# A change to a kernel

A Trainium2 kernel in raw Bass. Each change is traced through the code before it is run; then its result is given, and at the end why.

## The inputs

From the reference program:

~~~python
D_MODEL = 1024
BATCH = 1
SEQ = 256
DEPTH = 2
HEAD_DIM = 64
NSA_HEADS = 4
DIFF_HEADS = 4
FOX_HEADS = 8
NSA_WIDTH = NSA_HEADS * HEAD_DIM
DIFF_WIDTH = DIFF_HEADS * HEAD_DIM
FOX_WIDTH = FOX_HEADS * HEAD_DIM
MIX_WIDTH = NSA_WIDTH + DIFF_WIDTH + FOX_WIDTH
NSA_KV_HEADS = 1
NSA_GROUP = NSA_HEADS // NSA_KV_HEADS
NSA_BRANCHES = 3
CMP_BLOCK = 32
CMP_STRIDE = 16
CMP_HIDDEN = 256
SLC_BLOCK = 64
SLC_TOPK = 16
WINDOW = 512
DIFF_QK_DIM = HEAD_DIM // 2
DIFF_V_DIM = HEAD_DIM
D_FF = 2752
PLE_DIM = 256
ROPE_THETA = 10000.0
QUERY_BLOCK = 128
SLC_QUERY_BLOCK = 32
LN_EPS = 1e-5
NEG_BIG = -1e30
DEEPNORM_ALPHA = (2.0 * DEPTH) ** 0.25
DEEPNORM_BETA = (8.0 * DEPTH) ** -0.25
IN_SPLITS = (
    NSA_WIDTH,
    6 * NSA_KV_HEADS * HEAD_DIM,
    NSA_BRANCHES * NSA_HEADS,
    2 * DIFF_HEADS * DIFF_QK_DIM,
    2 * DIFF_HEADS * DIFF_QK_DIM,
    DIFF_HEADS * DIFF_V_DIM,
    FOX_WIDTH, FOX_WIDTH, FOX_WIDTH,
    FOX_HEADS,
)
IN_COLS = sum(IN_SPLITS)
N_MOD = 9
def setup_inputs(seed=0):
    out = dict(first_inputs(seed))
    for name, value in second_inputs(seed + 1).items():
        if name != "x":
            out[name + "_2"] = value
    return out
def setup_inputs(seed=0):
    import zlib
    import numpy as np
    out = dict(_drawn_inputs(seed))
    spreads = {}
    factors = {'fox_b_f': 51.448,
     'nsa_pos_k': 200.0,
     'nsa_pos_v': 200.0,
     'nsa_phi_k1': 28.798,
     'nsa_phi_k2': 28.361,
     'diff_lambda': 5.678,
     'diff_subln_g': 176.418,
     'ple_b_gate': 22.853,
     'conv_pw1_b_2': 8.0,
     'conv_dw_b_2': 6.09,
     'conv_ln_g_2': 3.005,
     'conv_ln_b_2': 8.0,
     'conv_pw2_b_2': 5.129,
     'attn_sink_2': 8.0,
     'nsa_phi_v1': 3.256,
     'nsa_phi_v2': 2.95}
    for name, (base, spread) in spreads.items():
        noise = np.random.default_rng([zlib.crc32(name.encode()), seed]).standard_normal(out[name].shape)
        drawn = base * np.exp(spread * noise) if base else spread * noise
        out[name] = __import__('jax').numpy.asarray(drawn.astype(out[name].dtype))
    for name, factor in factors.items():
        out[name] = (out[name] * factor).astype(out[name].dtype)
    return out
~~~

## The kernel

This version passes the check below. Parts that the changes do not touch are left out, as marked.

~~~python
import math
from contextlib import ExitStack
import numpy as np
import concourse.bass as bass
from concourse import mybir
P = 128
D = 1024
KT = D // P
S = 256
ST = S // P
DEPTH = 2
FF = 2816
FT = FF // P
Q = 512
RING = 11
STEPS = 11
LOOPS = FT // STEPS
AHEAD = 8
GROUPS = 18
NEG = -1e30
ALPHA = (2.0 * DEPTH) ** 0.25
CMP_BLOCK, CMP_STRIDE = 32, 16
NC = (S - CMP_BLOCK) // CMP_STRIDE + 1
HID = 256
# ... lines 25 to 30 stand in the diff
F32 = mybir.dt.float32
F32R = mybir.dt.float32r
ALU = mybir.AluOpType
ACT = mybir.ActivationFunctionType
AX = mybir.AxisListType
(T_CMP, T_KSLC, T_KWIN, T_FORGET, T_NQ, T_DQ, T_DK, T_FQ, T_FK) = (0, 1, 2, 3, 4, 6, 8, 10, 14)
PROJ_SCALE = [1.0, 1.0, 64 ** -0.5, 32 ** -0.5, 1.0, 64 ** -0.5, 64 ** -0.5, 1.0, 1.0]
V_SLC, V_WIN, V_DIFF, V_FOX, V_ALL = 0, 64, 128, 384, 896
def columns():
    widths = [("ident", P), ("swap64", P), ("swap32", P), ("swapax", P), ("mean", P), ("row_sel", 2), ("low", P), ("high", P),
              ("nsa_cos", S), ("nsa_sin", S), ("diff_cos", S), ("diff_sin", S), ("ax_cos", S), ("ax_sin", S),
              ("cmp_add", ST * NC), ("cmp_mul", ST * NC), ("kc_cos", NC), ("kc_sin", NC),
# ... lines 43 to 53 left out
def lay_constants(inp):
    place, width = columns()
    c = np.zeros((P, width), np.float32)
    def put(name, a, rows=slice(0, P)):
        s, w = place[name]
        c[rows, s:s + w] = a
# ... lines 60 to 86 left out
    seen = (ends[None, None, :] <= np.arange(S).reshape(ST, P).T[:, :, None])
# ... lines 88 to 117 left out
def stream():
    def ffn(key):
        for t in range(FT):
            if t % STEPS == 0:
                yield ("up", key, t, 8, False)
            elif t % STEPS > 1:
# ... lines 124 to 128 left out
    fills = [("ada", l, g, 8, True) for l in range(DEPTH) for g in range(GROUPS)][::-1]
    for l in range(DEPTH):
        yield from ffn(("ffn1", l))
        yield fills.pop()
# ... lines 133 to 140 left out
        yield fills.pop()
        yield from (("rows", ("w_out", l), t, 2, False) for t in range(KT - 2))
        yield ("rows", ("w_out", l), KT - 2, 4, False)
        yield fills.pop()
        yield from ffn(("ffn2", l))
        yield fills.pop()
# ... lines 147 to 150 left out
        if l == DEPTH - 1:
            yield fills.pop()
    for l in range(DEPTH):
        yield fills.pop()
        yield from ffn(("ffn1_2", l))
        yield fills.pop()
        if l == 0:
            for t in range(KT):
                for a in range(2):
                    yield ("up_half", ("conv", 0), (t, a), 2, False)
                    yield fills.pop()
            yield fills.pop()
            yield fills.pop()
            yield ("tile", ("pw2", 0), 0, 4, False)
            yield from (("tile", ("pw2", 0), t, 2, False) for t in range(2, KT))
            yield fills.pop()
        else:
# ... lines 168 to 170 left out
            for _ in range(LATE_FILLS):
                yield fills.pop()
            yield fills.pop()
            yield from tiles(("wo", 0), KT)
        yield from ffn(("ffn2_2", l))
    assert not fills
def raw_quarters():
    return [raw for _, _, _, n, raw in stream() for _ in range(n)]
def lay_weights(inp):
# ... lines 180 to 226 left out
    items = list(stream())
# ... lines 228 to 235 left out
    for kind, key, t, n, _ in items:
# ... lines 237 to 239 left out
        elif kind == "up_half":
# ... lines 241 to 243 left out
        elif kind in ("down", "rows"):
            w = once(kind, key, lambda: by_k(down(key) if kind == "down" else matrix(key)))
            parts = [w[:, i, a * Q:a * Q + Q] for a in range(2) for i in range(t, t + n // 2)]
        elif kind == "tile":
            w = once("tile", key, lambda: by_k(matrix(key)))
            parts = [w[:, 4 * a:4 * a + 4, i * P:i * P + P].reshape(P, -1) for a in range(2) for i in range(t, t + n // 2)]
        elif kind == "values":
            parts = [once("values", key, lambda: by_k(matrix(key)))[:, :, 2 * t * P:2 * t * P + 2 * P].reshape(P, -1)]
        elif kind == "ada":
            parts = [once("ada", key, lambda: by_k(inp["ada_w_2"][key]))[:, :, t * Q:t * Q + Q].reshape(P, -1)]
        elif kind == "phi":
            parts = [np.concatenate([inp[m][key].reshape(CMP_BLOCK, 64, HID).transpose(1, 0, 2)
                                     for m in ("nsa_phi_k1", "nsa_phi_v1")], axis=0).reshape(P, -1)[:, t * n * Q:(t + 1) * n * Q]]
        elif kind == "phi2":
            k2, v2 = by_k(inp["nsa_phi_k2"][key]), by_k(inp["nsa_phi_v2"][key])
            parts = [np.concatenate([k2, k2], axis=2).reshape(P, -1), np.zeros((P, Q - 2 * P), np.float32), v2.reshape(P, -1)]
        elif kind == "ple_p":
# ... lines 261 to 280 left out
    def __call__(self, sem, n=1):
# ... lines 282 to 285 left out
def build(nc, weights, consts, norms, x_in, tokens_in, ctx_in, out, n_quarters):
# ... lines 287 to 289 left out
    with ExitStack() as stack:
        def sb(name, shape, dt=F32):
            return stack.enter_context(nc.sbuf_tensor(name, shape, dt))
        def sem(name):
            return stack.enter_context(nc.semaphore(name))
# ... lines 295 to 309 left out
        mods = sb("mods", [P, NMOD, KT, 2])
# ... lines 311 to 358 left out
        square = hidden
# ... lines 360 to 367 left out
        def c(name, rows=slice(0, P)):
            s, w = place[name]
            return cst[rows, s:s + w]
# ... lines 371 to 384 left out
        normed_by_act = sem("normed_by_act")
        normed_by_dve = sem("normed_by_dve")
        x_turned = sem("x_turned")
        quarter_done = sem("quarter_done")
        high_ready = sem("high_ready")
        low_ready = sem("low_ready")
        silu_ready = sem("silu_ready")
        hidden_ready = sem("hidden_ready")
        h_high = sem("h_high")
        h_low = sem("h_low")
        z_ready = sem("z_ready")
        stat_ready = sem("stat_ready")
# ... lines 397 to 402 stand in the diff
        scaled_ready = sem("scaled_ready")
        norm_ready = sem("norm_ready")
        shifted = sem("shifted")
        in_ready = sem("in_ready")
        sig_ready = sem("sig_ready")
        res_ready = sem("res_ready")
        dve_step = sem("dve_step")
        act_step = sem("act_step")
        stored = sem("stored")
        result_ready = sem("result_ready")
        proj_ready = sem("proj_ready")
# ... lines 414 to 499 left out
        def fills_before(l, n):
            return GROUPS * l + 6 * n + (4 if (n, l) != (2, 1) else 6)
        def has_fill(n, l):
            return (n, l) != (2, 1)
# ... lines 504 to 522 left out
        def pieces(T):
            return [(k, h, cols) for k in range(KT) for h, cols in enumerate(halves(T))]
# ... lines 525 to 560 left out
        def _(sp):
            def load(n, source):
                sp.dma_start(raw[:, n, :], source).then_inc(landed[n], 16)
            def slot_free(q, lap=None):
                before = q - RING
                if RAW[before]:
                    sp.wait_ge(quarter_done, before + 1 + RING)
                else:
                    n = sum(not a for a in RAW[:before + 1])
# ... lines 570 to 591 left out
        class PE:
            def __init__(self, pe):
# ... lines 594 to 596 left out
                self.fills = 0
                self.turns = 0
# ... lines 599 to 619 left out
            def quarter(self, lap=None):
                q, lo = self.q, self.split + 1
                assert not RAW[q]
# ... lines 623 to 626 left out
            def raw_quarter(self):
                q = self.q
                assert RAW[q]
# ... lines 630 to 634 left out
            def group(self, outs, T, lap=None, coming=None, halves=(0, 1)):
                for a in halves:
                    quarters = []
                    for i in range(4):
                        k = 4 * a + i
                        for n, (o, first) in enumerate(outs):
# ... lines 641 to 655 left out
            def ffn(self, T, rms=False):
# ... lines 657 to 687 left out
                        self.done(m)
                for _ in range(2):
                    pe.wait_ge(h_low, self.seen(h_low))
                for a in range(2):
                    two = [self.quarter(), self.quarter()]
                    for i in range(4):
                        d = 4 * a + i
                        for n, (h, lo) in enumerate(two):
                            w = (h[:, i * P:i * P + P], lo[:, i * P:i * P + P])
                            hs = split_at(FT - 2 + n, T)
                            m = self.mm3(y_tile(T, d), w, hs, False, n == 1, skip_group_check=True)
                            if i == 3:
# ... lines 700 to 706 stand in the diff
                    h, lo = lhs(f)
                    return self.mm3(ps[:, 4 + 2 * t + a, :], (h[:, rows], lo[:, rows]), w, first, last, skip_group_check=True)
                for f in range(n - 2):
                    ready(f)
                    for a in range(2):
                        w = self.quarter()
                        for t in range(ST):
                            m = product(t, a, f, w, f == 0, False)
                        self.done(m)
                ready(n - 2)
                ready(n - 1)
                w = [[self.quarter() for _ in range(2)] for _ in range(2)]
# ... lines 719 to 731 left out
            def power(self, T, bank, k):
                n = T // 4
                for j in range(4):
                    m = self.mm(ps[32 * j:32 * j + 32, bank, 0:n], c("mean")[:, 0:32], square[:, k, j * n:j * n + n], k == 0, k == KT - 1,
                                skip_group_check=True)
                if k == KT - 1:
                    m.then_inc(stat_ready, 1)
            def power_of(self, T, k):
                self.pe.wait_ge(sq_ready, self.seen(sq_ready))
                self.power(T, 0, k)
            def spread(self, T, bank):
                n = T // 4
                self.pe.wait_ge(recip_ready, self.seen(recip_ready))
                for part in range(2):
                    for half in range(2):
                        rows = slice(32 * (2 * half + part), 32 * (2 * half + part) + 32)
                        self.mm(ps[:, bank + half, part * n:part * n + n], c("mean", rows), std[rows, 0:n], True, True).then_inc(rstd_ready, 1)
# ... lines 749 to 757 stand in the diff
                if self.turns:
                    self.pe.wait_ge(cols_taken, self.turns)
                self.turns += 1
                self.pe.wait_ge(rows_taken, self.turns)
                for i in range(4):
                    m = self.mm(ps[:, bank, 2 * i:2 * i + 2], row_buf[:, i * P:i * P + P], c("row_sel"), True, True)
                m.then_inc(rows_turned, 1)
# ... lines 765 to 778 stand in the diff
                    self.mm(ps[:, bank, :], r(ident_r[:]), r(low_r[:].unsqueeze(1).broadcast_to([P, 4, P])), True, True, skip_group_check=True)
            def fills_out(self):
                if self.fills:
                    self.pe.wait_ge(rows_taken, self.fills)
                if self.turns:
                    self.pe.wait_ge(cols_taken, self.turns)
            def post_norm(self, scale, eps, g, b):
                pe, seen = self.pe, self.seen
                def turn(t, k):
                    at = k % 2 * S + t * P
                    return nc.tensor.transpose(ps[:, 4 + k // 2, at:at + P], tokens_block(t, k), c("ident"))
                self.fill(2, 3)
                pe.wait_ge(z_ready, seen(z_ready, 4))
                pe.wait_ge(normed_by_act, seen(normed_by_act))
                for k in range(KT):
                    turn(0, k)
                pe.wait_ge(normed_by_dve, seen(normed_by_dve))
                for k in range(KT):
                    if k == 4:
                        pe.wait_ge(normed_by_act, seen(normed_by_act))
                    m = turn(1, k)
                    if k % 2 == 1:
# ... lines 801 to 818 stand in the diff
                self.group([(ps[:, d, 0:S], True) for d in range(4)], S, coming=coming)
                w = [self.raw_quarter() for _ in range(4)]
                p = self.raw_quarter()
                for k in range(2):
                    for a in range(2):
                        for i in range(4):
                            d = 4 * a + i
                            m = self.mm(y_tile(S, d), w[2 * k + a][:, i * P:i * P + P], p[:, k * S:k * S + S], k == 0 and d % 2 == 0, k == 1,
                                        skip_group_check=True)
                        m.then_inc(quarter_done, 2 if k and a else 1)
                for d in range(4, KT):
                    self.pe.wait_ge(sig_ready, self.seen.now(sig_ready) + d - 3)
# ... lines 831 to 835 left out
            def mixer(self, l):
# ... lines 837 to 945 left out
                def scores(first):
# ... lines 947 to 953 left out
                    for m in range(2):
                        for n, (a, b) in enumerate(((high_at, high_at), (low_at, high_at), (high_at, low_at))):
                            for j in pair:
                                qt, kt, p0, wd, _, _ = JOBS[j][1][m]
                                rows = slice(p0, p0 + wd)
                                self.mm(ps[:, score_bank(j), m * S:m * S + kw], r(a(qt)[rows, 0, own]), r(b(kt)[rows, 0, 0:kw]),
                                        m == 0 and n == 0, False, skip_group_check=True)
                    for j in pair:
                        for m in range(2):
                            p0, wd, _, fh = JOBS[j][1][m][2:]
                            rows = slice(p0, p0 + wd)
                            if fh is not None:
                                self.mm(ps[:, score_bank(j), m * S:m * S + kw], r(pick_r[rows, fh:fh + 1].broadcast_to([64, P])), r(forget_r[rows, 0:kw]),
# ... lines 967 to 971 left out
                def blocks(j):
                    t, maps, _, _ = JOBS[j]
                    return [(m, kb, m * S + kb * P, v) for m, (_, _, _, _, v, _) in enumerate(maps) for kb in range(t + 1)]
                self.jobs(len(JOBS), 2, scores, blocks, lambda j, kb, v: val[:, kb, v:v + 64], lambda j: JOBS[j][0] + 1)
                pe.wait_ge(out_taken, seen.now(out_taken))
                self.stream(10)
# ... lines 978 to 981 left out
            def values(self, o, rows):
                for a in range(4):
                    h, lo = self.quarter()
                    for t in rows:
                        for i in range(2):
                            k = 2 * a + i
                            at = 256 * (t - rows[0])
# ... lines 989 to 991 left out
            def jobs(self, n, maps, scores, blocks, v_of, kbs):
                pe, seen = self.pe, self.seen
                e0, p0, o0 = seen.now(exp_done), seen.now(probs_t_ready), seen.now(out_taken)
                for j in range(n + 3):
# ... lines 996 to 999 left out
                    if 2 <= j <= n + 1:
# ... lines 1001 to 1004 left out
                        for i, (m, kb, at, v) in enumerate(blocks(a)):
                            o = nc.tensor.transpose(ps[:, 3 + a % 2, i * P:i * P + P], probs[:, a % 3, at:at + P], c("ident"))
                        o.then_inc(turned, 1)
                    if j >= 3:
# ... lines 1009 to 1012 left out
                        for i, (m, kb, at, v) in enumerate(blocks(a)):
                            o = self.mm(ps[:, 5 + a % 2, m * P:m * P + P], probs_t[:, a % 2, i * P:i * P + P],
                                        v_of(a, kb, v).unsqueeze(1).broadcast_to([P, 2, 64]), kb == 0, kb == kbs(a) - 1)
                        o.then_inc(out_ready, 1)
                seen(exp_done, maps * n), seen(probs_t_ready, n), seen(out_taken, n)
            def turn_heads(self):
                pe, seen = self.pe, self.seen
                pe.wait_ge(heads_whole, seen(heads_whole))
                for t in range(ST):
                    for b in range(2):
                        for i in range(4):
                            o = nc.tensor.transpose(ps[:, 2 * t + b, i * P:i * P + P], heads[:, t, (4 * b + i) * P:(4 * b + i) * P + P], c("ident"))
                        o.then_inc(heads_turned, 1)
                pe.wait_ge(in_ready, seen(in_ready, 4))
# ... lines 1027 to 1033 stand in the diff
                pe, seen = self.pe, self.seen
                coming = self.coming_input(512)
                for n in range(KT):
                    if n >= 2:
                        pe.wait_ge(conv_taken, seen.now(conv_taken) + n - 1)
                    for a in range(2):
                        self.group([(ps[:, 2 * (n % 2) + g, :], True) for g in range(2)], 512, coming=coming if n == 0 else None, halves=(a,))
                        self.fill(6, 7)
                seen(conv_taken, KT)
                self.fill(6, 7)
                self.fill(6, 7)
                for k in range(KT):
                    self.stat(512, 0, z_ready, conv_out, k)
                self.stream(12, 2)
                for k in range(KT):
                    if k % 2 == 0:
                        pe.wait_ge(sq_ready, seen(sq_ready))
                    self.power(512, 1, k)
                self.stream(6, 2)
                self.spread(512, 4)
                self.stream(14, 2)
                coming = self.coming_input(S)
                self.fills_out()
# ... lines 1057 to 1063 stand in the diff
                seen(in_ready, 2 * KT)
                self.group([(ps[:, 0, 0:S], True), (ps[:, 0, S:512], False)], S, coming=[i0 + 2 * k + 1 for k in range(KT)])
                pe.wait_ge(in_ready, seen.now(in_ready))
                for n in range(2, 10):
                    o = ps[:, n // 2, n % 2 * S:n % 2 * S + S] if n < 8 else ps[:, 4 + n % 2, :]
                    self.tile(o, S if n < 8 else 512)
                self.fills_out()
                for a in range(4):
                    h, lo = self.quarter()
                    for t in range(4):
                        for i in range(2):
                            k = 2 * a + i
# ... lines 1076 to 1089 left out
                def scores(first):
                    pair = (first, first + 1)
                    for n, (a, b) in enumerate(((zh, zh), (zl, zh), (zh, zl))):
                        for j in pair:
                            t, p, g, i = JOBS2[j]
                            rows = slice(64 * i, 64 * i + 64)
                            at = S * (4 * p + g) + t * P
                            self.mm(ps[:, score_bank(j), :], r(flat(a)[rows, at:at + P]), r(flat(b)[rows, 2048 + 512 * p:2048 + 512 * p + 512]),
                                    n == 0, False, skip_group_check=True)
                    for j in pair:
                        t = JOBS2[j][0]
                        self.mm(ps[:, score_bank(j), P:2 * P] if t == 0 else ps[:, score_bank(j), 0:P], r(ident_r[:]), r((low_r if t == 0 else high_r)[:]),
                                False, True, skip_group_check=True).then_inc(score_ready, 1)
                def v_of(j, kb, v):
                    t, p, g, i = JOBS2[j]
                    return v_at[:, kb, 64 * (2 * p + i):64 * (2 * p + i) + 64]
                self.jobs(len(JOBS2), 1, scores, lambda j: [(0, kb, kb * P, None) for kb in range(4)], v_of, lambda j: 4)
                self.fill(7, 4)
                self.turn_heads()
# ... lines 1109 to 1116 stand in the diff
            stages(PE(pe))
        class Act:
            def __init__(self, act):
                self.act, self.seen = act, Seen()
                self.by_tile = False
                self.q = 0
                self.s = 0
                self.n = 0
                self.fills = 0
                self.taken = 0
            def f(self, out, in_, func, **kw):
                return nc.scalar.activation(out, in_, func, **kw)
# ... lines 1129 to 1141 left out
            def ahead(self, n=0):
                while self.s < self.q + n + AHEAD:
                    self.high()
# ... lines 1145 to 1168 left out
            def ffn(self, T, rms=False):
# ... lines 1170 to 1172 left out
                self.take_rows()
# ... lines 1174 to 1195 left out
            def take_rows(self):
                if self.taken == self.fills:
                    return
                self.act.wait_ge(quarter_done, self.rows_at + RING)
                if self.taken:
                    self.act.wait_ge(rows_turned, self.taken)
                self.taken += 1
                self.f(row_buf[:], ps[:, self.rows_bank, :], ACT.Copy).then_inc(rows_taken, 1)
            def fill(self, rows=4, cols=6):
                self.take_rows()
                self.q += KT
                self.rows_at, self.rows_bank = self.q, rows
                self.fills += 1
            def root_first(self):
                self.f(spare[:], c("eps")[:, 0:1], ACT.Sqrt)
            def roots_of(self, T, bank):
                self.f(std[:, 0:T // 4], ps[:, bank, 0:T // 4], ACT.Sqrt, bias=c("eps")[:, 4:5], scale=1.0 / D).then_inc(std_ready, 1)
            def scaled(self, T, func, bias, splits):
# ... lines 1214 to 1219 stand in the diff
            def post_norm(self, scale, eps, g, b):
                act, seen = self.act, self.seen
                self.root_first()
                self.fill(2, 3)
                for t in range(ST):
                    act.wait_ge(moments_ready, seen(moments_ready))
                    self.f(root[:, t:t + 1], mean_var[:, t, 1:2], ACT.Sqrt, bias=c("eps")[:, eps:eps + 1]).then_inc(std_ready, 1)
                    act.wait_ge(unit_ready, seen(unit_ready))
                    own = tokens(t) if t == 0 else tokens(t, 2, 2)
                    self.f(own, own, ACT.Identity, bias=unit[:, t, 1:2], scale=unit[:, t, 0:1]).then_inc(normed_by_act, 1)
                for k in range(KT):
                    act.wait_ge(shifted, seen(shifted))
                    self.f(r(zh[:, k, 0:S]), x[:, k, 0:S], ACT.Copy).then_inc(norm_ready, 1)
                    if k < 2:
                        self.ahead(2 * k - 6)
                    if k == 2:
                        self.take_rows()
                    if k in (3, 5, 7):
                        self.ahead(k // 2 - 4)
                seen(in_ready, KT)
            def pre_norm(self, T, n, l):
                act, seen = self.act, self.seen
# ... lines 1242 to 1247 stand in the diff
                    if (n, l) != (0, 0) or k % 2 == 0:
                        act.wait_ge(res_ready, seen(res_ready, T // S if (n, l) != (0, 0) else 1))
                    self.f(square[:, k, 0:T], x[:, k, 0:T], ACT.Square).then_inc(sq_ready, 1)
                if self.by_tile:
                    self.q += 2 * KT
                    self.by_tile = False
                if has_fill(n, l):
                    self.fill(6, 7)
                elif self.taken < fills_before(l, n):
                    self.take_rows()
                self.ahead(-7 if T == 512 else -5)
# ... lines 1259 to 1269 stand in the diff
                self.take_rows()
                for d in range(KT):
                    if d < 4:
                        self.act.wait_ge(quarter_done, self.q + 5 + d + RING)
                        if d == 3:
                            self.q += 13
                            self.ahead(2)
                    else:
                        self.used(2)
                    self.f(square[:, d, 0:S], ps[:, d % 4, d // 4 * S:d // 4 * S + S], ACT.Sigmoid,
                           bias=c(f"ple_b{l}")[:, d:d + 1]).then_inc(sig_ready, 1)
                if l == DEPTH - 1:
                    self.fill()
            def mixer(self, l):
                act, seen = self.act, self.seen
                self.ahead(4)
                self.take_rows()
# ... lines 1287 to 1354 left out
                self.take_rows()
# ... lines 1356 to 1392 left out
            def conv(self):
# ... lines 1394 to 1407 left out
                for n in range(1, KT):
                    act.wait_ge(conv_taken, seen.now(conv_taken) + n + 1)
                    for t in range(SIDES[n]):
# ... lines 1411 to 1415 left out
                        if n == KT - 1:
                            if t in (2, 7):
                                self.fill(6, 7)
                            if t == 11:
                                self.take_rows()
# ... lines 1421 to 1426 left out
                        if t == 5:
                            self.take_rows()
# ... lines 1429 to 1438 left out
                for k in range(0, KT, 2):
                    act.wait_ge(dev_ready, seen(dev_ready))
                    self.f(square[:, k:k + 2, :], conv_out[:, k:k + 2, :], ACT.Square).then_inc(sq_ready, 1)
# ... lines 1442 to 1450 left out
            def attention(self):
# ... lines 1452 to 1472 left out
                self.take_rows()
# ... lines 1474 to 1481 left out
                self.take_rows()
                self.turn_heads()
                self.by_tile = True
            def finish(self):
                act, seen = self.act, self.seen
                self.root_first()
                for k in range(KT):
                    act.wait_ge(res_ready, seen(res_ready))
                    self.f(square[:, k, 0:S], x[:, k, 0:S], ACT.Square).then_inc(sq_ready, 1)
# ... lines 1491 to 1495 left out
        class Dve:
            def __init__(self, dve):
# ... lines 1498 to 1503 left out
                self.fills = 0
                self.taken = 0
# ... lines 1506 to 1526 left out
            def ahead(self, n=0):
                while self.s < self.q + n + AHEAD:
                    self.low()
# ... lines 1530 to 1577 left out
            def y_wait(self, T, d):
                if self.by_tile and self.paired and d < 2:
                    self.used(1 if d else 3)
                elif self.by_tile:
                    self.used(2 if T == 512 else 4)
                elif d % 4 == 3:
# ... lines 1584 to 1586 left out
            def take_cols(self, bank):
                if self.taken == self.fills:
                    return
                g = self.taken % GROUPS
                self.taken += 1
                self.dve.wait_ge(rows_turned, self.taken)
                nc.vector.tensor_copy(mods_raw[:].rearrange("p a k c -> p (a k c)")[:, 8 * g:8 * g + 8], ps[:, bank, 0:8]).then_inc(cols_taken, 1)
                if g % 2 == 1:
                    self.dve.wait_ge(cols_taken, self.taken)
                    self.modulation((self.taken - 1) // GROUPS, g // 2)
            def fill(self, rows=4, cols=6):
                self.take_cols(cols)
                self.q += KT
                self.fills += 1
            def filled(self):
                self.q += KT
                self.fills += 1
            def modulation(self, l, at):
                b = c(f"ada_b{l}")[:, at * KT:at * KT + KT].unsqueeze(2).broadcast_to([P, KT, 2])
                i = self.tt(mods[:, at], mods_raw[:, at], b, ALU.add)
                if at % 3 == 1:
                    self.link(i)
                    gn = c(f"norm_g{l}")[:, at // 3 * KT:at // 3 * KT + KT].unsqueeze(2).broadcast_to([P, KT, 2])
                    i = self.stt(mod_a[:, at // 3], mods[:, at], 1.0, gn, ALU.add, ALU.mult)
                elif at in (2, 8):
                    self.link(i)
                    i = self.ts(mods[:, at], mods[:, at], 0.5, None, ALU.mult)
                i.then_inc(mods_ready, 1)
            def tokens_wait(self):
                if self.norms == 0:
                    self.dve.wait_ge(tokens_landed, 16)
                elif self.norms % 3 == 0:
# ... lines 1619 to 1621 left out
            def post_norm(self, scale, eps, g, b):
                v, seen = self.dve, self.seen
                end = self.q + RING
                pending = self.taken < self.fills
# ... lines 1626 to 1628 left out
                def moments_of(t, a):
# ... lines 1630 to 1635 left out
                    self.stt(z, z, scale, y, ALU.mult, ALU.add).then_inc(z_ready, 1)
# ... lines 1637 to 1653 left out
                for m in range(KT + 1):
                    if m < KT:
                        if m % 2 == 0:
                            v.wait_ge(x_turned, seen(x_turned))
                        self.ts(x[:, m, 0:S], turned_x(m), g[:, m:m + 1], b[:, m:m + 1], ALU.mult, ALU.add).then_inc(shifted, 1)
                    if m >= 1:
# ... lines 1660 to 1665 left out
                        if k == 2 and pending:
                            self.take_cols(3)
                        if k in (3, 5, 7):
                            self.ahead(k // 2 - 4)
                self.ahead()
            def recip_of(self, T):
                self.dve.wait_ge(std_ready, self.seen(std_ready))
                nc.vector.reciprocal(std[:, 0:T // 4], std[:, 0:T // 4]).then_inc(recip_ready, 1)
            def pre_norm(self, T, n, l):
                v, seen = self.dve, self.seen
                if (n, l) == (0, 0):
                    v.wait_ge(ctx_landed, 16)
# ... lines 1678 to 1688 stand in the diff
                rstd = ps[:, 4:6, 0:T // 2]
                items = pieces(T)
                per = T // S
                for m in range(len(items) + 1):
                    if m < len(items):
                        k, h, cols = items[m]
                        if T == 512:
                            self.stt(wide[:, k, cols], x[:, k, cols], mod_a[:, n, k, h:h + 1], rstd[:, h], ALU.mult, ALU.mult).then_inc(scaled_ready, 1)
                        else:
                            self.stt(in_halves(wide[:, k, cols]), in_halves(x[:, k, cols]), mod_a[:, n, k, h:h + 1], rstd, ALU.mult, ALU.mult).then_inc(scaled_ready, 1)
                    if m >= 1:
                        k, h, cols = items[m - 1]
# ... lines 1701 to 1707 stand in the diff
                    self.take_cols(7)
                self.ahead()
            def ple(self, l):
                v, seen = self.dve, self.seen
                self.ahead()
                projected = self.q + 13 + RING
                for n in range(4):
                    self.ahead(4)
                    self.q += 9 if n == 1 else 4
                    v.wait_ge(sig_ready, seen(sig_ready, 2))
                    if n == 0:
                        v.wait_ge(quarter_done, projected)
                    self.link(self.tt(square[:, 2 * n:2 * n + 2, 0:S], square[:, 2 * n:2 * n + 2, 0:S], y_bank(n), ALU.mult))
                    self.tt(x[:, 2 * n:2 * n + 2, 0:S], x[:, 2 * n:2 * n + 2, 0:S], square[:, 2 * n:2 * n + 2, 0:S], ALU.add).then_inc(res_ready, 1)
# ... lines 1722 to 1724 left out
            def rotate(self, x2, bank, name):
# ... lines 1726 to 1731 left out
                self.tt(x2, x2, t, ALU.add).then_inc(rope_ready, 1)
                v.wait_ge(rope_ready, seen(rope_ready))
            def mixer(self, l):
# ... lines 1735 to 1739 left out
                nc.vector.tensor_reduce(lam_s[:, 0:2], lam_t[:].rearrange("p (a b) -> p a b", a=2), AX.X, ALU.add).then_inc(lam_in, 1)
# ... lines 1741 to 1755 left out
                for half in range(2):
                    rows = slice(64 * half, 64 * half + 64)
                    a = raw[rows, :]
                    window = bass.AP(a.tensor, a.offset, [list(a.ap[0]), [1, CMP_BLOCK], [CMP_STRIDE, NC]])
                    pos = c(f"pos{l}", rows).unsqueeze(2).broadcast_to([64, CMP_BLOCK, NC])
                    self.tt(block_kv[rows, :, NC * half:NC * half + NC], window, pos, ALU.add).then_inc(blocks_ready, 1)
                self.used(4)
                v.wait_ge(proj_ready, pr0 + 2)
                self.link(self.ts(fl[:, 3, :], proj[0:8, T_FORGET, :], c(f"fox_b{l}", slice(0, 8)), None, ALU.add))
# ... lines 1765 to 1773 left out
                nc.vector.tensor_tensor_scan(forget, fl[:, 3, :], fl[:, 3, :], 0.0, ALU.add, ALU.bypass).then_inc(forget_ready, 1)
                v.wait_ge(lam_act, seen(lam_act))
                self.link(self.stt(lam_s[:, 2:3], lam_s[:, 1:2], -lam_init, lam_s[:, 0:1], ALU.add, ALU.subtract))
# ... lines 1777 to 1803 left out
                self.tt(kc[:], kc[:], kc_t[:], ALU.add).then_inc(kc_ready, 1)
# ... lines 1805 to 1807 left out
                add = c("cmp_add").rearrange("p (t c) -> p t c", t=ST).unsqueeze(2).broadcast_to([P, ST, 2, NC])
                for i in range(2):
                    src = ps[:, 4 + i, 0:64].rearrange("p (t s c) -> p t s c", t=ST, s=2)[:, :, :, 0:NC]
                    self.link(self.tt(sc[:, :, i:4:2, 0:NC], src, add, ALU.add))
# ... lines 1812 to 1815 left out
                self.link(nc.vector.tensor_reduce(cmp_s[:], s3, AX.X, ALU.add))
# ... lines 1817 to 1844 left out
                def take(j, b):
# ... lines 1846 to 1859 left out
                    else:
# ... lines 1861 to 1863 left out
                        self.link(self.tt(dst, dst, half, ALU.add))
# ... lines 1865 to 1873 left out
                nc.vector.tensor_reduce(rms[:].rearrange("p (t h) -> p t h", t=ST), sq, AX.X, ALU.add).then_inc(rms_in, 1)
# ... lines 1875 to 1886 left out
            def turn_heads(self):
                v, seen = self.dve, self.seen
                for t in range(ST):
                    for b in range(2):
                        v.wait_ge(heads_ready, seen(heads_ready))
                        rows = slice(t * P, t * P + P)
                        self.tt(r(zl[:, 4 * b:4 * b + 4, rows]), ps[:, 2 * t + b, :].rearrange("p (k q) -> p k q", k=4),
                                zh[:, 4 * b:4 * b + 4, rows], ALU.subtract).then_inc(in_ready, 1)
# ... lines 1895 to 1911 left out
            def residual(self, T, g):
                v, seen = self.dve, self.seen
                assert self.taken >= GROUPS * (self.residuals // 3) + 2 * g + 2
                self.residuals += 1
                for k, h, cols in pieces(T):
                    if h == 0 and (T == 512 or k % 2 == 0):
                        self.y_wait(T, k if T == 512 else k + 1)
                    self.stt(x[:, k, cols], y_tile(T, k)[:, cols], mods[:, g, k, h:h + 1], x[:, k, cols], ALU.mult, ALU.add).then_inc(res_ready, 1)
                v.wait_ge(res_ready, seen(res_ready, KT * T // S))
            def conv(self):
# ... lines 1922 to 1927 left out
                def gate(n):
                    v.wait_ge(sig_ready, seen(sig_ready))
                    self.stt(conv_in[:, n, :, PAD:PAD + S], ps[:, 2 * (n % 2), :].rearrange("p (a s) -> p a s", a=2), c("pw1_b")[:, n:n + 1],
                             gated[:, n % 2, :].rearrange("p (a s) -> p a s", a=2), ALU.add, ALU.mult).then_inc(conv_taken, 1)
# ... lines 1932 to 1946 left out
                for n in range(KT):
# ... lines 1948 to 1950 left out
                    if n == 0:
                        self.link(self.ts(acc, conv_in[:, n, :, 0:S], w[:, n, 0:1], c("conv_b")[:, n:n + 1], ALU.mult, ALU.add))
# ... lines 1953 to 1955 left out
                    for t in range(first, TAPS):
                        last = t == TAPS - 1
                        i = self.stt(part if last else acc, conv_in[:, n, :, t:t + S], w[:, n, t:t + 1], part if n and t == first else acc, ALU.mult, ALU.add)
# ... lines 1959 to 1969 left out
                        if n >= KT - 2 and t == TAPS - 4 or n == 0 and t in (3, PAD - 1, 17, 24, TAPS - 1) or 0 < n < KT - 2 and t in (first + 6, TAPS - 4):
                            self.take_cols(7)
# ... lines 1972 to 1990 left out
                self.link(self.tt(cmp_s[:], c("pw2_b"), mods[:, 5, :, 0], ALU.mult))
                self.link(self.tt(cmp_m[:], c("pw2_b"), mods[:, 5, :, 1], ALU.mult))
                for k, h, cols in pieces(512):
                    i = self.ts(x[:, k, cols], x[:, k, cols], (cmp_s, cmp_m)[h][:, k:k + 1], None, ALU.add)
                self.link(i)
                self.by_tile = self.paired = True
            def low_by_pool(self, n):
                for q in range(self.q, self.q + n):
                    assert not RAW[q] and q >= self.s - n
# ... lines 2000 to 2002 left out
            def attention(self):
# ... lines 2004 to 2026 left out
                def take(j, b):
# ... lines 2028 to 2030 left out
                    self.link(self.tt(sums[:, j, 0:1], sums[:, j, 0:1], sink_e[:, j:j + 1], ALU.add))
# ... lines 2032 to 2047 left out
        def _(dve):
            stages(Dve(dve))
        @block.gpsimd
        def _(pool):
            pool.dma_start(x[:, :, S:512], tokens_in).then_inc(tokens_landed, 16)
            first = 0
            for kind, key, _, n, _ in stream():
                if key == ("conv", 0):
                    break
                first += n
            starts = [first + (2 + KT) * h for h in range(2 * KT)]
            def low_of(n, i):
# ... lines 2060 to 2065 stand in the diff
                pool.wait_ge(norm_gb_landed, 16 * (m + 1))
                for t in range(ST):
                    nc.gpsimd.tensor_tensor(tokens(t), tokens(t), norm_gb[:, 0], ALU.mult).then_inc(pool_step, 1)
                for t in range(ST):
                    pool.wait_ge(pool_step, ST * m + t + 1)
                    i = nc.gpsimd.tensor_tensor(tokens(t), tokens(t), norm_gb[:, 1], ALU.add)
# ... lines 2072 to 2077 stand in the diff
            for i in range(2):
                low_of(2, i)
            for n in range(1, KT):
                part = conv_out[:, n, :]
                for t in range(SIDES[n]):
                    at = side_before[n] + t
                    pool.wait_ge(side_product, at + 1)
                    if at:
                        pool.wait_ge(side_added, at)
                    if t == 0:
                        nc.gpsimd.tensor_scalar(part, side[:, at % 4, :], c("conv_b")[:, n:n + 1], None, ALU.add).then_inc(side_added, 1)
                    else:
                        nc.gpsimd.tensor_tensor(part, part, side[:, at % 4, :], ALU.add).then_inc(side_added, 1)
                    if t in (1, 2) and n < KT - 1:
                        low_of(n + 1, 1 + t)
# ... lines 2093 to 2098 stand in the diff
def kernel(**inputs):
    import concourse.bacc as bacc
    from concourse.bass_utils import run_bass_kernel_spmd
    inp = {k: np.asarray(v) for k, v in inputs.items()}
    weights = lay_weights(inp)
    n_quarters = weights.shape[0]
    arrays = {
        "weights": weights,
        "consts": lay_constants(inp),
        "norms": lay_norms(inp),
        "x_in": lay_rows(inp["x"]),
        "tokens_in": lay_tokens(inp["x"]),
# ... lines 2111 to 2119 left out
~~~

## The check

Each version is built for the chip and then run in the instruction-level simulator with its race detector on. The run must end, and the outputs must be finite and agree with the reference within bounds. A version can fail by a data race, a semaphore race, a deadlock, NaN or inf, wrong values, a read of memory that it has not written, or a refusal by the build. The simulator fills memory that was never written with NaN and refuses most reads of bytes that still belong to an earlier tile. The race detector takes semaphore waits and drains, with what follows from them, as order. Queue order serves between TensorE's matmuls and transposes, except in the row-tile case below; on another engine it does not order a compute instruction's write after an earlier compute instruction's read, whatever the distance. It also counts as data races, when nothing orders them, two engines on one PSUM bank and 32-partition quadrant, reads included; two matmuls from different row tiles of one tiling mode into one bank and quadrant; and two Pool instructions in which different Q7 cores both read or both write the same 16 partitions, the cores being counted from each operand's start partition. A wait on an engine's compute instruction covers its earlier compute instructions. Most reads of SBUF or PSUM bytes last written under another tensor's name are refused, padding included.

## Change 1, to the kernel above

~~~diff
--- before.py
+++ after.py
@@ -25,6 +25,7 @@
 TAPS = 31
 SIDES = (0, 7, 9, 9, 9, 9, 9, 13)
 LATE_FILLS = 3
+SUMMED = 6
 PAD = (TAPS - 1) // 2
 NMOD = 9
 PITCH = 32
@@ -397,6 +398,7 @@
         y_ready = sem("y_ready")
         dev_ready = sem("dev_ready")
         sq_ready = sem("sq_ready")
+        power_summed = sem("power_summed")
         std_ready = sem("std_ready")
         recip_ready = sem("recip_ready")
         rstd_ready = sem("rstd_ready")
@@ -700,7 +702,6 @@
                                 self.done(m)
                         if i < 3 and (T == 512 or d % 2 == 1):
                             m.then_inc(y_ready, 1)
-                        self.follow(T, d)
             def rows_product(self, n, lhs, ready):
                 def product(t, a, f, w, first, last):
                     rows = slice(t * P, t * P + P)
@@ -749,9 +750,14 @@
                     if part == 0:
                         self.pe.wait_ge(rstd_ready, self.seen.now(rstd_ready) + 2)
                 self.seen(rstd_ready, 4)
-            def follow(self, T, d):
-                if d >= 2:
-                    self.power_of(T, d - 2)
+            def summed_power(self, T, early=False):
+                self.seen(sq_ready, SUMMED)
+                self.pe.wait_ge(power_summed, self.seen(power_summed, SUMMED - 1))
+                self.power(T, 0, 0)
+                if early:
+                    self.turn_rows(2)
+                for k in range(SUMMED, KT):
+                    self.power_of(T, k)
             def turn_rows(self, bank):
                 if self.turns == self.fills:
                     return
@@ -765,14 +771,14 @@
             def fill(self, rows=4, cols=6):
                 self.turn_rows(cols)
                 self.fill_rows(rows)
-            def fill_rows(self, rows):
+            def fill_rows(self, rows, ks=range(KT)):
                 if self.fills == 0:
                     self.pe.wait_ge(cs_ready, 1)
-                for k in range(KT):
+                for k in ks:
                     w = self.raw_quarter()
                     strip = slice(32 * (k % 4), 32 * (k % 4) + 32)
                     self.done(self.mm(ps[strip, rows, :], cs[:, k, :], w, k < 4, k >= 4))
-                self.fills += 1
+                self.fills += KT - 1 in ks
             def stream(self, n, bank=5):
                 self.pe.wait_ge(masks_ready, 3)
                 for _ in range(n):
@@ -801,18 +807,26 @@
                         m.then_inc(x_turned, 1)
                 self.stream(4, 0)
             def pre_norm(self, T, n, l):
-                for k in range(KT) if (n, l) == (0, 0) else (6, 7):
-                    self.power_of(T, k)
+                early = has_fill(n, l) and self.turns < fills_before(l, n)
+                if not has_fill(n, l) and self.turns < fills_before(l, n):
+                    self.turn_rows(3)
+                if (n, l) == (0, 0):
+                    self.turn_rows(7)
+                    for k in range(KT):
+                        self.power_of(T, k)
+                else:
+                    self.summed_power(T, early)
                 if has_fill(n, l):
-                    self.turn_rows(7)
-                elif self.turns < fills_before(l, n):
-                    self.turn_rows(3)
-                assert self.turns >= fills_before(l, n)
-                self.stream(2, 1)
+                    self.fill_rows(6, range(0, 6))
+                else:
+                    self.stream(4, 1)
                 self.spread(T, 4)
                 if has_fill(n, l):
-                    self.fill_rows(6)
-                self.stream(4 if has_fill(n, l) else 12, 1)
+                    self.fill_rows(6, range(6, KT))
+                    if not early:
+                        self.turn_rows(7)
+                assert self.turns >= fills_before(l, n)
+                self.stream((4 if early else 1) if has_fill(n, l) else 12, 1)
             def ple(self, l):
                 coming = self.coming_input(S)
                 self.fills_out()
@@ -1027,7 +1041,6 @@
             def square_product(self, T, coming=None):
                 for d in range(KT):
                     self.tile(y_tile(T, d), T, coming=coming if d == 0 else None)
-                    self.follow(T, d)
             def residual(self, T, g):
                 pass
             def conv(self):
@@ -1057,7 +1070,6 @@
                 self.group([(y_tile(512, d), True) for d in range(2)], 512, coming=coming)
                 for d in range(2, KT):
                     self.tile(y_tile(512, d), 512)
-                    self.follow(512, d)
             def attention(self):
                 pe, seen = self.pe, self.seen
                 i0 = seen.now(in_ready)
@@ -1109,8 +1121,7 @@
                 self.fills_out()
                 self.square_product(S)
             def finish(self):
-                for k in (6, 7):
-                    self.power_of(S, k)
+                self.summed_power(S)
                 self.spread(S, 4)
         @block.tensor
         def _(pe):
@@ -1214,6 +1225,8 @@
                 for n, (k, h, cols) in enumerate(pieces(T)):
                     self.act.wait_ge(scaled_ready, self.seen(scaled_ready))
                     self.f(r(zh[:, k, cols]), self.src[:, k, cols], func, bias=bias(k, h)).then_inc(norm_ready, 1)
+                    if n == 1:
+                        self.take_rows()
                     if n in splits:
                         self.ahead(splits.index(n) - 4)
                 self.seen(in_ready, len(pieces(T)))
@@ -1242,6 +1255,7 @@
                 if (n, l) == (0, 0):
                     act.wait_ge(ctx_landed, 16)
                 self.root_first()
+                self.take_rows()
                 for k in range(KT):
                     if self.by_tile:
                         self.ahead(min(2 * k + 6, 2 * KT + 2))
@@ -1259,11 +1273,9 @@
                 act.wait_ge(stat_ready, seen(stat_ready))
                 self.roots_of(T, 0)
                 self.ahead(-5)
-                self.take_rows()
-                self.ahead(-4)
                 act.wait_ge(mods_ready, 9 * l + 3 * n + 1)
                 self.src = wide
-                self.scaled(T, ACT.Identity, lambda k, h: mods[:, 3 * n, k, h:h + 1], (1, 4, 7, 10) if T == 512 else (0, 2, 4, 6))
+                self.scaled(T, ACT.Identity, lambda k, h: mods[:, 3 * n, k, h:h + 1], (3, 5, 7, 10) if T == 512 else (0, 2, 4, 6))
                 self.ahead()
             def ple(self, l):
                 self.ahead()
@@ -1678,11 +1690,11 @@
                 early = self.taken < fills_before(l, n)
                 if has_fill(n, l):
                     self.filled()
+                if early:
+                    self.take_cols(2 if has_fill(n, l) else 3)
+                assert self.taken >= fills_before(l, n)
                 self.recip_of(T)
-                if early:
-                    self.take_cols(7 if has_fill(n, l) else 3)
-                assert self.taken >= fills_before(l, n)
-                self.ahead(-7 if T == 512 else -5)
+                self.ahead(-6 if T == 512 else -5)
                 v.wait_ge(mods_ready, 9 * l + 3 * n + 2)
                 v.wait_ge(rstd_ready, seen(rstd_ready, 4))
                 seen(stat_ready)
@@ -1701,7 +1713,7 @@
                         v.wait_ge(norm_ready, seen(norm_ready))
                         self.stt(r(zl[:, k, cols]), wide[:, k, cols], mods[:, 3 * n, k, h:h + 1], zh[:, k, cols], ALU.add, ALU.subtract).then_inc(in_ready, 1)
                         if k == 0 and h == per - 1:
-                            self.ahead(-4)
+                            self.ahead(-5 if T == 512 else -4)
                         if k in (1, 3, 5, 7) and h == per - 1:
                             self.ahead(k // 2 - 4)
                 if has_fill(n, l) and not early:
@@ -2060,6 +2072,12 @@
                 q = starts[2 * n + i // 2] + i % 2
                 pool.wait_ge(high_ready, sum(not a for a in RAW[:q + 1]))
                 nc.gpsimd.tensor_tensor(r(low[:, q % RING, :]), raw[:, q % RING, :], high[:, q % RING, :], ALU.subtract).then_inc(low_ready, 1)
+            def sum_squares(T, before, norms_before):
+                for k in range(1, SUMMED):
+                    pool.wait_ge(sq_ready, before + k + 1)
+                    if k > 1:
+                        pool.wait_ge(power_summed, norms_before * (SUMMED - 1) + k - 1)
+                    nc.gpsimd.tensor_tensor(square[:, 0, 0:T], square[:, 0, 0:T], square[:, k, 0:T], ALU.add).then_inc(power_summed, 1)
             for m in range(2 * DEPTH):
                 pool.wait_ge(shifted, KT * (m + m // 2 + 1))
                 pool.dma_start(norm_gb[:].rearrange("p a b c -> p (a b c)"), norms[m]).then_inc(norm_gb_landed, 16)
@@ -2072,6 +2090,7 @@
                 i.then_inc(tokens_ready, 1)
             pool.wait_ge(shifted, KT * 3 * DEPTH)
             pool.dma_start(x[:, :, S:512], ctx_in).then_inc(ctx_landed, 16)
+            sum_squares(512, KT, 0)
             pool.wait_ge(low_ready, sum(not a for a in RAW[:starts[2]]))
             for i in range(4):
                 low_of(1, i)
@@ -2093,6 +2112,9 @@
                 if n < KT - 2:
                     low_of(n + 2, 0)
                     low_of(n + 2, 1)
+            squares = 2 * KT + KT // 2
+            for m, T in enumerate((512, 512, 512, S, S)):
+                sum_squares(T, squares + KT * m, m + 1)
             pool.wait_ge(result_ready, 1)
             pool.dma_start(out, wide[:, :, 0:S]).then_inc(stored, 16)
             pool.wait_ge(stored, 16)
~~~

### Trace

1. Hunks in order.
- `SUMMED = 6` and semaphore `power_summed` are new.
- `self.follow(T, d)` goes from ffn, `square_product` and the conv tail. `summed_power` replaces it: PSUM bank 0, plus bank 2 through `turn_rows(2)`.
- `fill_rows` takes a range `ks`, and `fills` rises only when k = 7 is in it.
- PE `pre_norm` is reordered: fill quarters 0 to 5 (bank 6) before `spread`, 6 and 7 after it, then `turn_rows(7)` if not early. At (0,0) there is also a `turn_rows(7)` at the start. `finish` calls `summed_power(S)`.
- Act: `take_rows` after `root_first` and at n == 1 of `scaled`; the one after the roots goes; splits change.
- Dve: the early `take_cols` uses bank 2 and comes before `recip_of`; `ahead` bounds change.
- Pool: `sum_squares` adds `square[:, 1..5]` into `square[:, 0]`, once before the conv lows and five times after the conv.

2. Are the Pool sums ordered? For k = 1, Pool waits `sq_ready >= before + 2`, so squares 0 and 1 exist. For k = 2 to 5 it also waits `norms_before * 5 + k - 1`, which orders its own read-modify-write chain. PE then waits for five more `power_summed`, so its read of square 0 follows the last add. The next Act write to that buffer follows `act.wait_ge(stat_ready, ...)`, which PE signals after k = 7, behind the summed matmul. Both inputs are SBUF and Pool is a legal engine for them. These accesses are ordered.

3. Do the counts of `sq_ready` fit? Norm (0,0) gives 8, so (1,0) starts at `KT`. The conv adds four, from `range(0, KT, 2)`, giving 16 + 4 = `2 * KT + KT // 2`. Then come (2,0), (0,1) and (1,1) at T = 512, and (2,1) and finish at S: five calls. No other increment of `sq_ready` is printed. PE's own count advances 6 + 1 + 1 = 8 per norm.

4. Does PE accumulate correctly? `power(T, 0, 0)` has the start flag, k = 6 adds, and k = 7 stops and increments `stat_ready`. On a T = 512 norm, square 5 implies that the residual has read tiles 0 to 5; bank 0 is then free. Bank 6 is written only after square 7, when the whole residual is done. The Trainium skill says the first matmul of a group clears the written-bits and the later ones add; the order here fits that.

5. How many fills are outstanding at (0,0)? The first half's printed stream has four `fills.pop()` per layer plus one in the last: 9. The second half prints 1 + 1 + 18 + 1 = 21 for l = 0 and 1 + 1 + 3 + 1 = 6 for l = 1. The sum is 36 = 2 * `GROUPS`, and `assert not fills` holds with no pop in the omitted lines. So fills = 9 at the start of (0,0).

6. Where do the turn counters stand there? In the passing version PE turned once in (0,0) before its fill, and Dve took once at the end, through `if has_fill(n, l) and not early:`. Dve's `filled()` had already raised its count to 10. Had the ninth already been taken, that `take_cols` would have awaited turn 10, which PE could not make before the next norm. So both counters entered at 8 and left at 9.

The same argument at (2,0) followed by (0,1) shows that ffn itself neither turns nor takes: the norm at (0,1) must find exactly one pending turn. Norm (1,0) was therefore early, 9 < `fills_before(0, 1)` = 6 + 4 = 10.

7. Run the new (0,0).
- PE: early is 8 < 4, false. `self.turn_rows(7)` makes turn 9. Act supplies rows 9 with its new `take_rows`, so this does not stall.
- The two `fill_rows` calls make fills = 10.
- `if not early: self.turn_rows(7)` finds turns 9 and fills 10, so it does not return. It waits `cols_taken >= 9` and `rows_taken >= 10`.
- Act takes rows 10 at n == 1 of `scaled`: its `quarter_done` and `rows_turned >= 9` are met.
- Dve takes column group 9 at the end of its norm.
- PE then writes group 10 to bank 7: turns = 10.
- Dve has only the single `take_cols(7)`, so taken = 9.

8. Is this skew present at other norms? At (2,0) fills are 29 and turns 28 on entry; the fill makes 30, the one end turn makes 29, and Dve takes 29. At (0,1) likewise, 30. Only (0,0) has a start turn as well as an end turn, so only there does PE run one ahead of Dve.

9. What follows in the ffn after (0,0)? It reuses the banks: `y_tile(512, d)` runs over eight tiles of 512 fp32, one bank each, which includes bank 7. The guard printed for such reuse is `fills_out`, with `self.pe.wait_ge(cols_taken, self.turns)`. It stands before the products in `ple` and before the final conv and attention products. With turns = 10 that wait needs take 10. Dve makes take 10 only in norm (1,0), after this ffn's residual, which needs PE's `y_ready`. PE waiting for Dve and Dve waiting for PE would never end. The middle of PE's ffn is left out, so whether the call stands there cannot be read. Act's ffn does open with `self.take_rows()`, the counterpart that precedes `fills_out` in `ple`.

10. If ffn lacks that guard, what then? At (1,0) PE computes early = 10 < 10, false, while Dve computes 9 < 10, true. Dve's `take_cols(2)` finds `rows_turned` already 10 and copies eight columns of bank 2, which hold the ffn's product instead of modulation group 10. `mod_a[:, 1]` is then wrong for half of the channel tiles. The values stay finite. Either way the split counters break the kernel.

11. Remaining places. In the conv PE starts with turns = fills = 11, so its first turn is empty and turns 12 to 28 follow. Dve takes 11 to 28, so nothing further sticks. The split `fill_rows` still signals each quarter. `finish` has 8 squares and 5 sums.

12. Weighing. The skew of one turn at (0,0) follows from printed lines on every schedule. Its earliest consequence is a wait for column take 10 inside the first ffn of the second half, a circular wait between PE and Dve. If the omitted ffn lines hold no such wait, wrong modulation values at (1,0) come next. A hang is forecast, with wrong values as the alternative.

Verdict before the run: it deadlocks (chance of passing: 10 in 100).

### Result

The version deadlocked.

~~~text
DeadlockException: Deadlock detected!
simulate(): machine quiescent with 8 timeline(s) still parked — deadlock:
  Core 0: ACT waits for PE, PE waits for DVE, DVE waits for ACT.
  The program has branches, so an instruction said to be still to come may never run.
  Core 0: ACT is stuck at I-21107 (Activation, kernel.py:1139): quarter_done (Sem125) is 841 and must be >= 842. PE I-10126 (Matmult, kernel.py:615) adds 1 on each pass of its loop, and PE is stuck in that loop at I-10266; 647 more instructions would add to it.
  Core 0: PE is stuck at I-10266 (RegisterAlu, just before kernel.py:615): cols_taken (Sem207) is 9 and must be >= 10. DVE I-27801 (TensorCopy, kernel.py:1605) would add 1, but comes 160 instructions after I-27458, where DVE is stuck; 26 more instructions would add to it.
  Core 0: DVE is stuck at I-27458 (TensorTensor, kernel.py:1547): high_ready (Sem126) is 711 and must be >= 712. ACT I-21013 (Activation, kernel.py:1139) adds 1 on each pass of its loop, and ACT is stuck in that loop at I-21107; 431 more instructions would add to it.
  Core 0: PL is stuck at I-30660 (TensorTensor, kernel.py:2080): sq_ready (Sem136) is 8 and must be >= 10. ACT I-21470 (Activation, kernel.py:1139) would add 1, but comes 202 instructions after I-21107, where ACT is stuck; 51 more instructions would add to it.
  Core 0: SP is stuck at I-31063 (FusedRegOps, just before kernel.py:565): low_ready (Sem127) is 711 and must be >= 712. PL I-
~~~

## Trying a fix

Steps 6, 7 and 9 found it: PE parks with `cols_taken` at 9 against 10, its extra turn at (0,0). ACT and DVE wait behind it on `quarter_done` and `high_ready`. Skip the end turn there; the start turn's `cols_taken` wait should stay ahead of the fill.

~~~diff
--- before.py
+++ after.py
@@ -824,5 +824,5 @@
                 if has_fill(n, l):
                     self.fill_rows(6, range(6, KT))
-                    if not early:
+                    if not early and (n, l) != (0, 0):
                         self.turn_rows(7)
                 assert self.turns >= fills_before(l, n)
~~~

PE and Dve both leave (0,0) at 9, fills at 10, so both call (1,0) early and handle turn 10 in bank 2. Act's tenth row take needs only `rows_turned` 9, which the start turn gives. The risk is a fault hidden so far: the later bank 2 turn, the five Pool sums after the conv, or bank 7 at the start turn, whose cover likely rests on the eighth column take. A pass is more likely than not. Chance of passing: 77 in 100.

The patched version passed the check.

The pass confirms that the turn counts were the fault and that nothing later in the run fails; the patched version was not run on a chip. The patch cures the fault. It gives up only the second turn at (0,0): group 10 is turned in (1,0), between the summed squares and the last two. Keeping the start turn rests on a guess at left-out lines about bank 7. A second Dve take at (0,0) would also even the counts there, untested.

## Why change 1 failed

The rule, from the code: every PE turn that a wait counts needs a DVE take that does not depend on PE passing that wait. Before the change `pre_norm` turned once at (0,0), and the single `self.take_cols(7)` at the end of DVE's norm matched it. The wait for `self.turns` then asked for no take of the next norm. A chip would hang too, since the waits are in the program itself.

The trace in hindsight. Steps 5 to 8 decided it, and they hold: 36 fills in all, 9 issued by the entry to (0,0), turns going 8 to 10 while takes go 8 to 9. Step 6 inferred the entry counts because lines before that norm are left out, and step 9 left open whether `ffn` holds the wait; the stop before norm (1,0) makes it likely that it does. Step 9's cycle named PE and DVE through `y_ready`; the reported one closes earlier, through ACT. Step 10's wrong modulation values belonged to the branch without that wait, never reached here. With turns at 9, the patched version takes the early path at (1,0) on both engines, so it lacks that fault.

To carry over. When a paired producer and consumer step is moved inside one engine's norm, count both engines' calls for every special case, such as the first norm, and compare them with the next wait whose threshold is the producer's own count.
